# A change to a kernel

A Trainium2 kernel in raw Bass. Each change is traced through the code before it is run; then its result is given, and at the end why.

## The inputs

From the reference program:

~~~python
D_MODEL = 1024
BATCH = 1
SEQ = 512
DEPTH = 2
N_MIXERS = 2
N_RET_LAYERS = (DEPTH + 1) // 2
N_GDN_LAYERS = DEPTH // 2
RET_HEADS = 4
RET_QK_DIM = D_MODEL // RET_HEADS
RET_V_DIM = 2 * D_MODEL // RET_HEADS
RET_QK_W = RET_HEADS * RET_QK_DIM
RET_V_W = RET_HEADS * RET_V_DIM
RET_IN_W = 2 * RET_QK_W + 2 * RET_V_W
RET_CHUNK = 128
ROPE_BASE = 10000.0
GDN_HEADS = 8
GDN_K_DIM = D_MODEL // GDN_HEADS
GDN_V_DIM = D_MODEL // GDN_HEADS
GDN_QK_W = GDN_HEADS * GDN_K_DIM
GDN_V_W = GDN_HEADS * GDN_V_DIM
GDN_CONV_CH = 2 * GDN_QK_W + GDN_V_W
GDN_IN_W = GDN_CONV_CH + GDN_V_W + 2 * GDN_HEADS
GDN_CHUNK = 64
CONV_WIDTH = 4
D_FF = 4 * D_MODEL
EPS = 1e-6
kernel_name = "hybrid_retention_gated_deltanet_trunk"
_drawn_inputs = setup_inputs
def setup_inputs(seed: int = 0) -> dict:
    key = jax.random.key(seed)
    ks = jax.random.split(key, 16)
    nr, nd = N_RET_LAYERS, N_GDN_LAYERS
    nrm = jax.random.normal
    x = nrm(ks[0], (BATCH, SEQ, D_MODEL), jnp.float32)
    norm_gains = 1.0 + 0.02 * nrm(ks[1], (DEPTH, 4, D_MODEL), jnp.float32)
    ret_w_in = nrm(ks[2], (nr, D_MODEL, RET_IN_W), jnp.float32) * D_MODEL ** -0.5
    ret_gn_gain = 1.0 + 0.02 * nrm(ks[3], (nr, RET_V_W), jnp.float32)
    ret_w_out = nrm(ks[4], (nr, RET_V_W, D_MODEL), jnp.float32) * RET_V_W ** -0.5
    gdn_w_in = nrm(ks[5], (nd, D_MODEL, GDN_IN_W), jnp.float32) * D_MODEL ** -0.5
    gdn_conv_w = nrm(ks[6], (nd, CONV_WIDTH, GDN_CONV_CH), jnp.float32) * CONV_WIDTH ** -0.5
    gdn_a_log = jnp.log(jax.random.uniform(ks[7], (nd, GDN_HEADS), jnp.float32, 1.0, 16.0))
    dt = jnp.exp(jax.random.uniform(ks[8], (nd, GDN_HEADS), jnp.float32,
                                    float(np.log(1e-3)), float(np.log(1e-1))))
    gdn_dt_bias = dt + jnp.log(-jnp.expm1(-dt))
    gdn_norm_gain = 1.0 + 0.02 * nrm(ks[9], (nd, GDN_V_DIM), jnp.float32)
    gdn_w_out = nrm(ks[10], (nd, GDN_V_W, D_MODEL), jnp.float32) * GDN_V_W ** -0.5
    mlp_w_up = nrm(ks[11], (DEPTH, D_MODEL, D_FF), jnp.float32) * D_MODEL ** -0.5
    mlp_w_down = nrm(ks[12], (DEPTH, D_FF, D_MODEL), jnp.float32) * D_FF ** -0.5
    return {"x": x, "norm_gains": norm_gains,
            "ret_w_in": ret_w_in, "ret_gn_gain": ret_gn_gain, "ret_w_out": ret_w_out,
            "gdn_w_in": gdn_w_in, "gdn_conv_w": gdn_conv_w, "gdn_a_log": gdn_a_log,
            "gdn_dt_bias": gdn_dt_bias, "gdn_norm_gain": gdn_norm_gain, "gdn_w_out": gdn_w_out,
            "mlp_w_up": mlp_w_up, "mlp_w_down": mlp_w_down}
def setup_inputs(seed=0):
    import zlib
    import numpy as np
    out = dict(_drawn_inputs(seed))
    spreads = {}
    factors = {}
    for name, (base, spread) in spreads.items():
        noise = np.random.default_rng([zlib.crc32(name.encode()), seed]).standard_normal(out[name].shape)
        drawn = base * np.exp(spread * noise) if base else spread * noise
        out[name] = __import__('jax').numpy.asarray(drawn.astype(out[name].dtype))
    for name, factor in factors.items():
        out[name] = (out[name] * factor).astype(out[name].dtype)
    return out
~~~

## The kernel

This version passes the check below. Parts that the changes do not touch are left out, as marked.

~~~python
from contextlib import ExitStack
import numpy as np
import concourse.bass as bass
from concourse import mybir
F32 = mybir.dt.float32
F32R = mybir.dt.float32r
U8 = mybir.dt.uint8
BF16 = mybir.dt.bfloat16
ALU = mybir.AluOpType
ACT = mybir.ActivationFunctionType
AX = mybir.AxisListType
P = 128
D = 1024
T = 512
KT = D // P
TT = T // P
# ... lines 17 to 22 left out
CONV = 4
UNITS = GH * TT
BLOCK = 32
CK = 4
GC = 512
HALF_TILES = FF // 2 // P
def shape_constants():
    half = RQK // 2
    inv_freq = (np.float32(10000.0) ** (-np.arange(half, dtype=np.float32) / np.float32(half))).astype(np.float32)
    angle = (np.arange(T, dtype=np.float32)[None, :] * inv_freq[:, None]).astype(np.float32)
    rope = np.stack([np.cos(angle), np.sin(angle)], axis=1).astype(np.float32)
    gap = np.arange(T)[None, :] - np.arange(P)[:, None]
# ... lines 35 to 41 left out
    return {"rope": rope, "decay": decay, "square": square}
class Plan:
# ... lines 44 to 50 left out
    def tile(self, name, shape, dtype, at=None):
        size = int(np.prod(shape[1:])) * {U8: 1, BF16: 2}.get(dtype, 4)
        if at is None:
            at = self.place(size)
        return self.nc.alloc_sbuf_tensor_at(name, list(shape), dtype, offset=at)
def hybrid_trunk(nc, x, norm_gains, ret_w_in, ret_gn_gain, ret_w_out, gdn_w_in, gdn_conv_w, gdn_a_log,
                 gdn_dt_bias, gdn_norm_gain, gdn_w_out, mlp_w_up, mlp_w_down, rope_c, decay_c, square_c,
                 out):
    plan = Plan(nc)
    KB = 1024
    resid = plan.tile("resid", [P, TT, D], F32)
    act_at = plan.place(32 * KB)
    act_hi = plan.tile("act_hi", [P, KT, T], F32R, act_at)
    act_lo = plan.tile("act_lo", [P, KT, T], F32R, act_at + 16 * KB)
    w_raw = plan.tile("w_raw", [P, 2, CK, GC], F32)
    w_hi = plan.tile("w_hi", [P, 2, CK, GC], F32R)
    w_lo = plan.tile("w_lo", [P, 2, CK, GC], F32R)
    gains_at = plan.place(8 * KB)
    gains = plan.tile("gains", [P, 2, D], F32, gains_at)
# ... lines 70 to 74 left out
    SS_MIX, ROOT_MIX, SS_RES, ROOT_RES, NEWTON, RSTD_MIX, RSTD_RES, EPS_COL, SS_HALF, HALF_EPS = \
        0, 1, 2, 3, 4, 7, 8, 9, 10, 11
    eps = stat[:, EPS_COL, 0:1]
    big_at = plan.place(0)
    def big(name, shape, dtype, kb):
        made = plan.tile(name, shape, dtype, big_at + int(kb * KB))
        size = int(np.prod(shape[1:])) * {U8: 1, BF16: 2}.get(dtype, 4)
        assert big_at + int(kb * KB) + size <= nc.sbuf_usable_end
# ... lines 83 to 88 stand in the diff
    rope_tmp = big("rope_tmp", [P, 4, T], F32, 64)
    rope = big("rope", [P, 2, T], F32, 72)
    score = plan.tile("score", [P, 2, TT, T], F32, act_at)
    decay = plan.tile("decay", [P, RH, T], F32, act_at + 16 * KB)
    bn = plan.tile("bn", [P, RH * TT, 16], F32, act_at + 24 * KB)
    centred = plan.tile("centred", [P, 3, RV], F32, act_at + 26 * KB)
    BN_MEAN, BN_VAR, BN_ROOT, BN_NEWTON, BN_RSTD = 6, 7, 8, 9, 12
    y_hi = big("y_hi", [P, VT, T], F32R, 0)
    y_lo = big("y_lo", [P, VT, T], F32R, 32)
    hid_hi = big("hid_hi", [P, HALF_TILES, T], F32R, 0)
    hid_lo = big("hid_lo", [P, HALF_TILES, T], F32R, 32)
    relu = big("relu", [P, 4, T], F32, 64)
    side_hi = [big(f"side_hi{n}", [P, CK, GC], F32R, 8 * n) for n in range(4)]
    side_lo = [big(f"side_lo{n}", [P, CK, GC], F32R, 32 + 8 * n) for n in range(4)]
    HI = [w_hi[:, 0, :, :], w_hi[:, 1, :, :]] + [t[:, :, :] for t in side_hi]
    LO = [w_lo[:, 0, :, :], w_lo[:, 1, :, :]] + [t[:, :, :] for t in side_lo]
    TAIL_SLOTS = (0, 1, 0, 2)
    HEAD_SLOTS = [(0, 1, 4, 5), (0, 1, 3, 4), (0, 1, 3, 4), (0, 1, 4, 5)]
    relu_sq = big("relu_sq", [P, 4, T], F32, 72)
    gk = big("gk", [P, GH, T], F32, 0)
    gv = big("gv", [P, GH, T], F32, 16)
    gq = big("gq", [P, GH, T], F32, 32)
    gz = big("gz", [P, 2, TT, GC], F32, 48)
    neg_l_t = big("neg_l_t", [P, UNITS, P], F32, 64)
    k_tok = [plan.tile("k_tok0", [P, UNITS // 2, P], F32, gains_at), big("k_tok1", [P, UNITS // 2, P], F32, 64)]
    x_in = big("x_in", [P, GH, P], F32, 72)
    o_in = big("o_in", [P, GH, P], F32, 76)
    block_l = big("block_l", [P, BLOCK, BLOCK], F32, 56)
    block_tmp = big("block_tmp", [P, BLOCK, BLOCK], F32, 60)
    attn = big("attn", [P, UNITS, P], F32, 80)
    go_hi = big("go_hi", [P, KT, T], F32R, 0)
    go_lo = big("go_lo", [P, KT, T], F32R, 32)
    ba_hi = big("ba_hi", [P, KT, P], F32R, 32)
    ba_lo = big("ba_lo", [P, KT, P], F32R, 36)
    ba_t = big("ba_t", [P, T], F32, 56)
    ba_cols = big("ba_cols", [P, TT, 2 * GH], F32, 58)
    conv_rows = big("conv_rows", [CONV * 3 * KT, P], F32, 59)
    ba_raw = big("ba_raw", [P, KT, 2 * GH], F32, 96.25)
    col = big("col", [P, 13, UNITS], F32, 96.25)
    (BETA, G, NEG_GCUM, EXP_G, EXP_TOT, EXP_REST, SS_K, SS_Q, R_K, N_K, R_Q, S_U, S_V) = range(13)
    EXP_G_Q = SS_Q
    z_gain = big("z_gain", [P, P], F32, 97.875)
    conv_w = big("conv_w", [P, CONV, 3 * KT], F32, 98.875)
    head_rows = big("head_rows", [P, 4, GH], F32, 99.25)
    g_rows = big("g_rows", [UNITS, P], F32, 62)
# ... lines 134 to 145 left out
    on = plan.tile("on", [P, TT, 6, GH], F32, dump_at)
    tall = lambda b: b[:, :].rearrange("p (k t) -> p k t", k=4)
    count = [0, 0, 0]
    def take(groups, chunks):
        was = tuple(count)
        for n, more in enumerate((groups, groups * chunks, groups * (chunks - 1))):
            count[n] += more
        return was
    def take_mlp():
        return [(take(4, 2), take(2, 4)) for _ in range(2)]
    RET_QK, RET_V, RET_G, RET_OUT = take(4, 2), take(4, 2), take(4, 2), take(2, 4)
    MLP = [take_mlp()]
    GDN_K, GDN_V, GDN_Q, GDN_Z, GDN_OUT = (take(2, 2) for _ in range(5))
# ... lines 159 to 161 left out
    NEXT_GROUP = [0, MLP[0][0][0][0], GDN_K[0], MLP[1][0][0][0], count[0]]
    GAIN_ROWS = [(None, (0, 0)), ((0, 1), (0, 2)), ((0, 3), (1, 0)), ((1, 1), (1, 2)), ((1, 3), None)]
    GAINS_LANDED = [16, 48, 80, 112, 128]
    with ExitStack() as ctx:
        bank = [ctx.enter_context(nc.psum_tensor(f"bank{n}", [P, T], F32)) for n in range(8)]
        sems = {}
        def sem(name):
            if name not in sems:
                sems[name] = ctx.enter_context(nc.semaphore(name))
            return sems[name]
        NEAR, FAR = slice(0, P // 2), slice(P // 2, P)
        QUARTERS = [slice(n * BLOCK, (n + 1) * BLOCK) for n in range(P // BLOCK)]
        Q_BANK = (2, 3, 4, 5, 6, 7, 4, 5)
        def batch_units(batch):
            return slice(batch * UNITS // 2, (batch + 1) * UNITS // 2)
        def small_cells(i):
            return slice(i * BLOCK, (i + 1) * BLOCK)
        def pair_cells(i):
            return slice(i * 2 * BLOCK, (i + 1) * 2 * BLOCK)
# ... lines 181 to 193 left out
            def link(self, ins):
                self.n += 1
                ins.then_inc(self.sem, 1)
                self.eng.wait_ge(self.sem, self.n)
        w_landed = [sem("w_landed0"), sem("w_landed1")]
        w_high = sem("w_high")
        w_ready = sem("w_ready")
        chunk_used = sem("chunk_used")
        bank_full = sem("bank_full")
        emptied = sem("emptied")
        block = ctx.enter_context(nc.Block())
        @block.sync
        def _(sp):
            def stream(start, groups, w, chunks, col0=0):
                c0 = start[1]
                rows = w.rearrange("(k p) n -> p k n", p=P)
                def load(g, j, cols):
                    if c0 or not isinstance(g, int):
                        sp.wait_ge(w_ready, g * (2 * chunks) + 2 * (c0 + j - 1))
# ... lines 213 to 223 stand in the diff
            def stream_mlp(layer):
                for half, (up, down) in enumerate(MLP[layer]):
                    stream(up, 4, mlp_w_up[layer], 2, half * FF // 2)
                    stream(down, 2, mlp_w_down[layer, half * FF // 2:(half + 1) * FF // 2, :], 4)
            stream(RET_QK, 12, ret_w_in[0], 2)
            stream(RET_OUT, 2, ret_w_out[0], 4)
            sp.dma_start(ba_raw[:, :, :], gdn_w_in[0].rearrange("(k p) n -> p k n", p=P)[:, :, 4 * D:GDN_IN])\
# ... lines 231 to 236 left out
            for m in range(TT):
                sp.wait_ge(sem("residual_low"), 3 * TT + m + 1)
                sp.dma_start(out[0, m * P:(m + 1) * P, 0:GC], resid[:, m, 0:GC]).then_inc(sem("stored"), 16)
                sp.wait_ge(sem("residual_done"), 3 * TT + m + 1)
                sp.dma_start(out[0, m * P:(m + 1) * P, GC:D], resid[:, m, GC:D]).then_inc(sem("stored"), 16)
            sp.wait_ge(sem("stored"), 16 * 2 * TT)
        @block.gpsimd
        def _(pool):
            def low_part(raw, before, slot, pieces=1):
                for half in range(2):
                    pool.wait_ge(w_high, before + (half + 1))
# ... lines 248 to 254 stand in the diff
                with pool.Fori(first // 2, last // 2) as i:
# ... lines 256 to 262 stand in the diff
                    low_side(c + j, HEAD_SLOTS[b][j])
            def norm_share(b):
                for m in range(2):
                    if b:
                        pool.wait_ge(sem("residual_done"), TT * (b - 1) + m + 1)
                        pool.wait_ge(sem("acts_transposed"), TT * (b - 1) + m + 3)
                    else:
                        pool.wait_ge(sem(f"x_landed{m}"), 16)
                    pool.wait_ge(sem("gains_landed"), GAINS_LANDED[b])
# ... lines 272 to 277 stand in the diff
            for n in range(RH * TT):
                h, m = n // TT, n % TT
                pool.wait_ge(sem("y_centred"), n + 1)
                y = gate[:, m, h * RV:(h + 1) * RV]
                nc.gpsimd.tensor_tensor(y, y, centred[:, n % 3, :], ALU.mult).then_inc(sem("y_gated"), 1)
            low_parts(RET_OUT[1] + 2, FIRST_CHUNK[1] - 2)
# ... lines 284 to 326 left out
            low_part(0, 2 * GDN_OUT[1], 0)
            pool.wait_ge(emptied, 4 * GDN_OUT[0])
# ... lines 329 to 333 left out
            low_part(1, 2 * GDN_OUT[1] + 2, 1)
# ... lines 335 to 353 left out
        def _(pe):
# ... lines 355 to 358 left out
            def part(c, j, parity, chunks, m, features_out, a_hi, a_lo, tokens=slice(0, T), fresh=False, slot=None):
                hi, lo = HI[j % 2 if slot is None else slot], LO[j % 2 if slot is None else slot]
                mm = slice(m * P, (m + 1) * P)
                dst = bank[4 * parity + m][:, tokens] if features_out else bank[4 * parity + m][:, :]
                for kt in range(CK):
                    if fresh and kt % (CK // 2) == 0:
                        pe.wait_ge(w_ready, c * 2 + (2 * j + 1 + kt // (CK // 2)))
                    k = j * CK + kt
                    ends = (k == 0, k == chunks * CK - 1)
                    if features_out:
                        done = three(dst, hi[:, kt, mm], lo[:, kt, mm], a_hi[:, k, tokens], a_lo[:, k, tokens], *ends)
                    else:
                        done = three(dst, a_hi[:, k, mm], a_lo[:, k, mm], hi[:, kt, :], lo[:, kt, :], *ends)
                return done
            def group(c, parity, chunks, features_out, a_hi, a_lo, aside={}, tiles=None):
                for j in range(chunks):
                    if tiles is not None:
                        pe.wait_ge(tiles[0], tiles[1] + CK * (j + 1))
                    for m in range(4):
                        done = part(c, j, parity, chunks, m, features_out, a_hi, a_lo, fresh=m == 0)
                        if j == chunks - 1:
                            done.then_inc(bank_full, 1)
                        elif m == 3:
# ... lines 382 to 384 left out
            def turn_tile(b, m):
                if b and m < 2:
                    pe.wait_ge(emptied, 4 * (NEXT_GROUP[b] - 1))
                pe.wait_ge(sem("normed"), TT * b + m + 1)
# ... lines 389 to 392 left out
                for k in range(KT):
                    done = pe.transpose(turned(m, k), normed[:, m % 2, k * P:(k + 1) * P], ident)
                done.then_inc(sem("acts_transposed"), 1)
            def last_group(norm, start, a_hi, a_lo):
                g0, c0, _ = start
                c = c0 + 2
                pe.wait_ge(emptied, 4 * g0)
                for m, j in ((0, 0), (1, 0), (0, 1), (1, 1), (2, 0), (3, 0), (2, 1), (3, 1)):
# ... lines 401 to 405 left out
                    elif m == 3:
                        done.then_inc(chunk_used, 1)
            def tail(norm, start, a_hi, a_lo):
                g0, c0, _ = start
                c = c0 + 4
                def one(m, j):
                    done = part(c, j, 1, 4, m, False, a_hi, a_lo, fresh=m == 0, slot=TAIL_SLOTS[j])
                    if j == 3:
                        done.then_inc(bank_full, 1)
                    elif m == 3:
                        done.then_inc(chunk_used, 1)
                pe.wait_ge(emptied, 4 * g0)
# ... lines 418 to 433 left out
            def groups(start, n, chunks, features_out, a_hi, a_lo):
                g0, c0, _ = start
                if g0:
                    pe.wait_ge(emptied, 4 * (g0 - 1))
                def pair(i):
                    group(i * (2 * chunks) + c0, 0, chunks, features_out, a_hi, a_lo)
                    if g0 or i:
                        pe.wait_ge(emptied, i * 8 + 4 * g0)
                    group(i * (2 * chunks) + (c0 + chunks), 1, chunks, features_out, a_hi, a_lo)
                if n == 2 or not g0:
                    for i in range(n // 2):
                        if i:
                            pe.wait_ge(emptied, i * 8 + 4 * (g0 - 1))
                        pair(i)
                    return
# ... lines 449 to 454 stand in the diff
                early, late = slice(0, 2 * P), slice(2 * P, T)
# ... lines 456 to 465 stand in the diff
                if b:
                    pe.wait_ge(emptied, 4 * NEXT_GROUP[b])
                for j in range(2):
                    for m in range(4):
                        part(c + 2, j, 1, 2, m, True, act_hi, act_lo, early, fresh=m == 0, slot=slots[2 + j])
                    if j == 0:
# ... lines 472 to 475 left out
                for g in range(2):
                    for j in range(2):
                        for m in range(4):
                            done = part(c + 2 * g, j, g, 2, m, True, act_hi, act_lo, late, slot=slots[2 * g + j])
# ... lines 480 to 485 left out
            def rest(start, n):
                g0, c0, _ = start
                for i in range(2, n):
                    pe.wait_ge(emptied, 4 * (g0 + i - 1))
                    group(c0 + 2 * i, i % 2, 2, True, act_hi, act_lo)
            def retention():
                pe.wait_ge(emptied, 4 * (RET_OUT[0] - 1))
                pe.wait_ge(sem("roped"), KT)
                def scores(h):
                    for i in range(TT):
                        if h:
                            pe.wait_ge(sem("decayed"), TT * (h - 1) + i + 1)
                        for d in range(2):
                            done = pe.matmul(bank[i][:, 0:T - i * P], qk_t[:, KT + 2 * h + d, i * P:(i + 1) * P],
                                             qk_t[:, 2 * h + d, i * P:T], start=d == 0, stop=d == 1)
                        done.then_inc(sem("scored"), 1)
                scores(0)
                for h in range(RH):
                    if h + 1 < RH:
                        scores(h + 1)
                    pe.wait_ge(emptied, 4 * RET_OUT[0])
# ... lines 507 to 530 left out
            def first_ret_out():
                turns = {(0, 0): (6, 8), (0, 2): (8, 12), (1, 0): (12, 16)}
                for j in range(4):
                    for m in range(TT):
# ... lines 535 to 538 left out
                        elif m == 3:
# ... lines 540 to 542 left out
            def mlp(layer):
                for half, (up, down) in enumerate(MLP[layer]):
                    if half:
                        groups(up, 4, 2, True, act_hi, act_lo)
# ... lines 547 to 549 left out
                    g0, c0, _ = down
                    pe.wait_ge(emptied, 4 * (g0 - 1))
                    group(c0, 0, 4, False, hid_hi, hid_lo, tiles=(sem("hid_low"), HALF_TILES * (2 * layer + half)))
                    if half:
                        tail(2 * layer + 2, down, hid_hi, hid_lo)
                    else:
                        pe.wait_ge(emptied, 4 * g0)
# ... lines 557 to 559 left out
            def drained(gi):
# ... lines 561 to 567 left out
                if gi == 5:
                    pe.wait_ge(sem("kq_squared"), 2 * GH)
                    pe.wait_ge(emptied, 4 * GDN_Z[0])
# ... lines 571 to 574 left out
            def turn_k(first):
                pe.wait_ge(emptied, 4 * GDN_V[0])
# ... lines 577 to 583 left out
            def turn_q(first):
                pe.wait_ge(emptied, 4 * GDN_Z[0])
# ... lines 586 to 590 left out
            def turn_v(first):
                pe.wait_ge(emptied, 4 * (GDN_Q[0] + 1))
# ... lines 593 to 609 left out
            def q_products(first, last):
                for h in range(first, last):
                    if h >= 6:
                        pe.wait_ge(sem("unit_scaled"), h - 3)
                    elif h >= 2:
                        pe.wait_ge(emptied, 4 * (GDN_OUT[0] - 1) + h - 1)
                    products(h, Q_BANK[h], gq).then_inc(sem("unit_prods"), 1)
            def triangles(first):
# ... lines 618 to 620 left out
                for i in range(2):
                    if first % 4 == 0:
                        pe.wait_ge(emptied, 4 * (g - 1) + 2 * i + 2)
                    b = (0 if first < 4 else 4) + 2 * i
                    products(first + i, b + 1, gk).then_inc(sem("tri_prods"), 1)
            def delta_projections():
                g0, c0, _ = GDN_K
                def beta_a():
                    pe.wait_ge(sem("ba_low"), 1)
                    for half in range(2):
                        tokens = slice(2 * half * P, 2 * (half + 1) * P)
# ... lines 632 to 635 left out
                def small_ones():
# ... lines 637 to 641 left out
                    rows = CONV * 3 * KT
# ... lines 643 to 646 left out
                for gi, (start, features_out, aside) in enumerate((
# ... lines 648 to 654 left out
                    pe.wait_ge(emptied, 4 * (start[0] + p - 1))
                    drained(gi)
                    group(start[1] + 2 * p, p, 2, features_out, act_hi, act_lo, aside)
            def delta_rule():
# ... lines 659 to 729 left out
                def cols(r):
                    return slice(r * P, (r + 1) * P)
# ... lines 732 to 804 left out
            def first_gdn_out():
                c = GDN_OUT[1]
                for m, j in ((0, 0), (1, 0), (2, 0), (0, 1), (3, 0), (1, 1), (2, 1), (3, 1)):
                    if m >= 2:
                        pe.wait_ge(sem("o_out"), 2 * TT)
                    pe.wait_ge(sem("o_low"), 2 * TT if m == 3 else 2 * (m + 1))
                    if (m, j) == (0, 1):
                        turn_out(TT - 1)
                    done = part(c, j, 0, 2, m, False, go_hi, go_lo, fresh=m == 0)
                    if j:
# ... lines 815 to 820 stand in the diff
            groups(RET_V, 8, 2, False, act_hi, act_lo)
            retention()
            first_ret_out()
            tail(1, RET_OUT, y_hi, y_lo)
            mlp(0)
            delta_projections()
            delta_rule()
            first_gdn_out()
            last_group(3, GDN_OUT, go_hi, go_lo)
            mlp(1)
        @block.scalar
        def _(act):
            chain = Chain(act, "act_step")
# ... lines 834 to 844 stand in the diff
                    act.wait_ge(w_landed[j % 2], i * (8 * chunks) + 16 * ((c0 + j) // 2 + 1))
                    if j == 1:
                        if g0 or not isinstance(i, int) or i:
                            act.wait_ge(bank_full, i * 4 + 4 * g0)
                    else:
                        act.wait_ge(chunk_used, i * (chunks - 1) + (u0 + j - 1))
                    high(j % 2)
            def empty(start, i, p, m, dst, func=ACT.Copy):
                act.wait_ge(bank_full, i * 4 + (4 * start[0] + m + 1))
                act.activation(dst, bank[4 * p + m][:, :], func).then_inc(emptied, 1)
            def load_gains(b):
                for n, row in enumerate(GAIN_ROWS[b]):
                    if row is not None:
                        act.dma_start(gains[:, n, :], norm_gains[row[0], row[1], :].partition_broadcast(P))\
                            .then_inc(sem("gains_landed"), 16)
# ... lines 860 to 864 left out
            def tail_splits(start):
                g0, c0, u0 = start
                act.wait_ge(chunk_used, u0 + 3 + 1)
                split_one(c0 + 4 + 2, TAIL_SLOTS[2])
                split_one(c0 + 4 + 3, TAIL_SLOTS[3])
            def half_squares(b):
                for m in range(TT):
                    act.wait_ge(emptied, 4 * (NEXT_GROUP[b] - 2) + m + 1)
                    act.activation(dump[:, 0:GC], mix[:, m, 0:GC], ACT.Square, accum_out=stat[:, SS_HALF, m:m + 1])\
                        .then_inc(sem("half_squared"), 1)
                    act.wait_ge(sem("half_squared"), TT * (b - 1) + m + 1)
            def mix_root(b, m):
                if b == 0:
                    return
                act.wait_ge(emptied, 4 * (NEXT_GROUP[b] - 1) + m + 1)
                sum_squares(mix[:, m, GC:2 * GC], m, SS_MIX)
                act.wait_ge(sem("half_eps_made"), TT * b)
                root(m, SS_MIX, ROOT_MIX, stat[:, HALF_EPS, m:m + 1], "mix_rooted")
            def resid_root(b, m):
                if b:
                    act.wait_ge(sem("residual_done"), TT * (b - 1) + m + 1)
                else:
                    act.wait_ge(sem(f"x_landed{m}"), 16)
                sum_squares(resid[:, m, :], m, SS_RES)
                root(m, SS_RES, ROOT_RES, eps, "resid_rooted")
            def norm_share(b, m):
                act.wait_ge(sem("share_gained"), 2 * b + m + 1)
                act.wait_ge(sem("rstd_made"), TT * b + m + 1)
                share = normed[:, m, GC:2 * GC]
                act.activation(share, share, ACT.Copy, scale=stat[:, RSTD_RES, m:m + 1])\
                    .then_inc(sem("normed_share"), 1)
            def high_acts(b, m):
                act.wait_ge(sem("acts_transposed"), TT * b + m + 1)
                for first, n, src in turned_pieces(m):
                    done = act.activation(act_hi[:, first:first + n, m * P:(m + 1) * P], src, ACT.Copy)
                    if (first + n) % 4 == 0:
                        done.then_inc(sem("act_high"), 1)
            def head_splits(b, first, last):
                c = FIRST_CHUNK[b]
                for j in range(first, last):
                    split_one(c + j, HEAD_SLOTS[b][j])
            def third_split(start):
                g0, c0, u0 = start
                act.wait_ge(chunk_used, u0 + 1)
                split_one(c0 + 4, 0)
            def norms(b, ready):
# ... lines 911 to 913 left out
                if b:
                    norm_share(b, 0)
                    resid_root(b, 1)
                else:
                    resid_root(b, 1)
                    norm_share(b, 0)
# ... lines 920 to 928 stand in the diff
                head_splits(b, 1, 2)
                mix_root(b, 3)
                resid_root(b, 2)
                if b == 2:
                    act.wait_ge(bank_full, 4 * NEXT_GROUP[b])
                head_splits(b, 2, 3)
                resid_root(b, 3)
# ... lines 936 to 947 stand in the diff
                .then_inc(sem("gn_gain_landed"), 16)
            third_split(RET_QK)
            for i in range(4):
                if i == 1:
                    act.wait_ge(bank_full, 4)
                    split_one(5, 1)
                elif i:
# ... lines 955 to 957 left out
            with act.Fori(0, 2) as i2:
                for p in range(2):
                    i = i2 * 2 + p
                    splits(RET_V, i, 2)
                    for m in range(4):
                        empty(RET_V, i, p, m, v_tm[:, m, bass.ds(i * GC, GC)])
            act.wait_ge(sem("roped"), KT)
            with act.Fori(0, 2) as i2:
                for p in range(2):
                    i = i2 * 2 + p
                    splits(RET_G, i, 2)
                    for m in range(4):
                        empty(RET_G, i, p, m, gate[:, m, bass.ds(i * GC, GC)], ACT.Silu)
            act.dma_start(decay[:, :, :], decay_c).then_inc(sem("decay_landed"), 16)
            act.wait_ge(sem("gate_gained"), 4 * TT)
            load_gains(1)
# ... lines 974 to 982 left out
            def scale_y(n):
# ... lines 984 to 987 left out
                act.activation(y, y, ACT.Copy, scale=bn[:, n, BN_RSTD:BN_RSTD + 1]).then_inc(sem("y_scaled"), 1)
            def high_y(first, last):
                for n in range(first, last):
                    h, m = n // TT, n % TT
                    act.wait_ge(sem("y_transposed"), n + 1)
                    act.activation(y_hi[:, 4 * h:4 * h + 4, m * P:(m + 1) * P], tall(y_bank(n)), ACT.Copy)\
# ... lines 994 to 1007 left out
            def mlp(layer):
                def up_group(i, p):
                    if half or isinstance(i, int) and i > 2:
                        splits(up, i, 2)
                    elif i == 1:
                        act.wait_ge(bank_full, 4 * up[0] + 4)
                        split_one(up[1] + 5, 1)
                    elif i == 2:
# ... lines 1016 to 1019 left out
                for half, (up, down) in enumerate(MLP[layer]):
                    if half:
                        with act.Fori(0, 2) as i2:
# ... lines 1023 to 1029 left out
                    if half == 0:
                        for m in range(TT):
                            empty(down, 0, 0, m, mix[:, m, 0:GC])
# ... lines 1033 to 1043 left out
            act.wait_ge(sem("normed"), 2 * TT)
# ... lines 1045 to 1049 left out
            act.dma_start(z_gain[:, :], gdn_norm_gain[0].partition_broadcast(P)).then_inc(sem("rows_landed"), 16)
            act.dma_start(head_rows[:, 0, :], gdn_dt_bias[0].partition_broadcast(P)).then_inc(sem("rows_landed"), 16)
            act.dma_start(head_rows[:, 1, :], gdn_a_log[0].partition_broadcast(P)).then_inc(sem("rows_landed"), 16)
            act.wait_ge(sem("ba_cleared"), 1)
            act.wait_ge(sem("ba_landed"), 16)
            act.activation(ba_hi[:, :, 0:2 * GH], ba_raw[:, :, :], ACT.Copy).then_inc(sem("ba_high"), 1)
# ... lines 1056 to 1067 left out
            def silu(gi):
                for m in range(4):
                    act.wait_ge(emptied, 4 * (order[gi // 2][0][0] + gi % 2) + m + 1)
# ... lines 1071 to 1104 left out
            for gi in range(8):
# ... lines 1106 to 1111 left out
                elif gi == 0:
# ... lines 1113 to 1116 left out
                    rows = CONV * 3 * KT
                    act.activation(conv_w[:, :, :].rearrange("p j k -> p (j k)"), bank[5][:, 2 * P:2 * P + rows],
                                   ACT.Copy).then_inc(sem("small_out"), 1)
# ... lines 1120 to 1141 left out
                if gi == 2:
                    act.wait_ge(sem("g_summed"), 1)
                    act.activation(g_rows[:, :], bank[7][0:UNITS, P:2 * P], ACT.Copy).then_inc(sem("g_rows_out"), 1)
# ... lines 1145 to 1153 left out
                if gi == 2:
                    act.wait_ge(sem("g_kept"), 16)
                    act.dma_start(attn[:, :, :].rearrange("p u t -> p (u t)"),
                                  g_spread.rearrange("u t -> (u t)").partition_broadcast(P)).then_inc(sem("g_spread"), 16)
# ... lines 1158 to 1208 left out
            def high_out(n):
                act.wait_ge(sem("o_turned"), n + 1)
                for half in range(2):
                    act.activation(go_hi[:, 4 * half:4 * half + 4, n * P:(n + 1) * P], tall(bank[4 + half]),
                                   ACT.Copy).then_inc(sem("o_high"), 1)
# ... lines 1214 to 1224 left out
            def scaled_heads(dst, b, q, n, column, done):
                for r in range(4):
                    h = 4 * q + r
                    u = h * TT + n
                    last = act.activation(dst[:, h, :], bank[b][:, r * P:(r + 1) * P], ACT.Copy,
# ... lines 1230 to 1245 left out
            load_gains(3)
# ... lines 1247 to 1252 left out
            act.wait_ge(sem("normed"), 4 * TT)
            act.wait_ge(sem("normed_share"), 8)
            load_gains(4)
            mlp(1)
        @block.vector
        def _(dve):
            chain = Chain(dve, "dve_step")
            link = chain.link
            def inv_root(x, root, temp, out_, scale=1.0, add=EPS, sign=1):
                t = [temp(n) for n in range(3)]
                dve.tensor_scalar(t[0], x, scale, add, ALU.mult, ALU.add)
                link(dve.reciprocal(t[1], root))
                if x.shape[-1] == 1:
                    link(dve.tensor_scalar(t[2], t[0], t[1], t[1], ALU.mult, ALU.mult))
                    link(dve.tensor_scalar(t[2], t[2], -0.5 * sign, 1.5 * sign, ALU.mult, ALU.add))
# ... lines 1268 to 1270 left out
                link(dve.tensor_scalar(t[2], t[2], -0.5, 1.5, ALU.mult, ALU.add))
                return dve.tensor_tensor(out_, t[1], t[2], ALU.mult)
            def col_of(n, m):
                return stat[:, n, m:m + 1]
            def first_half(b, more):
                g0 = NEXT_GROUP[b] - 2
                dve.wait_ge(sem("gains_landed"), GAINS_LANDED[b])
                dve.wait_ge(emptied, 4 * g0)
                for m in range(TT):
                    take_out(b, 0, m, more)
                for m in range(TT):
                    dve.wait_ge(sem("half_squared"), TT * (b - 1) + m + 1)
                    dve.tensor_scalar(col_of(HALF_EPS, m), col_of(SS_HALF, m), 1.0 / D, EPS, ALU.mult, ALU.add)\
                        .then_inc(sem("half_eps_made"), 1)
                    dve.tensor_tensor(mix[:, m, 0:GC], mix[:, m, 0:GC], gains[:, 0, 0:GC], ALU.mult)\
                        .then_inc(sem("half_gained"), 1)
            def take_out(b, p, m, more):
                dve.wait_ge(bank_full, 4 * (NEXT_GROUP[b] - 2 + p) + m + 1)
                dst = mix[:, m, p * GC:(p + 1) * GC]
                if more:
                    dve.tensor_tensor(dst, dst, bank[4 * p + m][:, :], ALU.add).then_inc(emptied, 1)
                else:
                    dve.tensor_copy(dst, bank[4 * p + m][:, :]).then_inc(emptied, 1)
            def mix_rstd(b, m):
                dve.wait_ge(sem("mix_rooted"), TT * (b - 1) + m + 1)
                link(inv_root(col_of(SS_MIX, m), col_of(ROOT_MIX, m), lambda n: col_of(NEWTON + n, m),
                              col_of(RSTD_MIX, m), 1.0 / D, col_of(HALF_EPS, m)))
            def add_mix(b, m):
                dve.wait_ge(sem("half_gained"), TT * b)
                low, high = slice(0, GC), slice(GC, 2 * GC)
                dve.scalar_tensor_tensor(resid[:, m, low], mix[:, m, low], col_of(RSTD_MIX, m), resid[:, m, low],
                                         ALU.mult, ALU.add).then_inc(sem("residual_low"), 1)
                link(dve.scalar_tensor_tensor(mix[:, m, high], mix[:, m, high], col_of(RSTD_MIX, m), gains[:, 0, high],
                                              ALU.mult, ALU.mult))
                dve.tensor_tensor(resid[:, m, high], resid[:, m, high], mix[:, m, high], ALU.add)\
                    .then_inc(sem("residual_done"), 1)
            def norm_tile(b, m):
                if b:
                    dve.wait_ge(sem("residual_done"), TT * (b - 1) + m + 1)
                dve.wait_ge(sem("resid_rooted"), TT * b + m + 1)
                inv_root(col_of(SS_RES, m), col_of(ROOT_RES, m), lambda n: col_of(NEWTON + n, m),
                         col_of(RSTD_RES, m), 1.0 / D).then_inc(sem("rstd_made"), 1)
                dve.wait_ge(sem("rstd_made"), TT * b + m + 1)
                if m >= 2:
# ... lines 1315 to 1323 stand in the diff
                        dve.wait_ge(sem("act_high"), 2 * (TT * b + m) + first // 4 + 1)
                    where = (slice(None), slice(first, first + n), slice(m * P, (m + 1) * P))
                    done = dve.tensor_tensor(act_lo[where], src, act_hi[where].bitcast(F32), ALU.subtract)
# ... lines 1327 to 1359 stand in the diff
            dve.wait_ge(sem("rope_landed"), 16)
            cos, sin = rope[:, 0, :], rope[:, 1, :]
            for n in range(KT):
                dve.wait_ge(emptied, 2 * n + 2)
                x1, x2 = qk_t[:, 2 * n, :], qk_t[:, 2 * n + 1, :]
                dve.tensor_tensor(rope_tmp[:, 0, :], x1, cos, ALU.mult)
# ... lines 1366 to 1369 left out
                dve.tensor_tensor(x2, rope_tmp[:, 2, :], rope_tmp[:, 3, :], ALU.add).then_inc(sem("roped"), 1)
                dve.wait_ge(sem("roped"), n + 1)
            dve.wait_ge(sem("gn_gain_landed"), 16)
            with dve.Fori(0, 4) as i:
                for m in range(TT):
                    dve.wait_ge(emptied, i * 4 + (4 * RET_G[0] + m + 1))
                    g = gate[:, m, bass.ds(i * GC, GC)]
                    dve.tensor_tensor(g, g, gains[:, :, :].rearrange("p a n -> p (a n)")[:, bass.ds(i * GC, GC)],
# ... lines 1378 to 1380 left out
            def decayed(h):
                for i in range(TT):
# ... lines 1383 to 1385 left out
                    dve.tensor_tensor(score[:, h % 2, i, i * P:T], bank[i][:, 0:T - i * P],
                                      decay[:, h, 0:T - i * P], ALU.mult).then_inc(sem("decayed"), 1)
# ... lines 1388 to 1392 left out
            def low_y(first, last):
                for n in range(first, last):
                    h, m = n // TT, n % TT
                    dve.wait_ge(sem("y_high"), n + 1)
                    where = (slice(None), slice(4 * h, 4 * h + 4), slice(m * P, (m + 1) * P))
# ... lines 1398 to 1414 left out
            def mlp(layer):
                for half, (up, down) in enumerate(MLP[layer]):
                    base = HALF_TILES * (2 * layer + half)
                    with dve.Fori(0, 4) as i:
                        for m in range(4):
                            dve.wait_ge(emptied, i * 4 + (4 * up[0] + m + 1))
# ... lines 1421 to 1448 left out
            def columns_between():
                dve.wait_ge(sem("cols_b"), 2)
                dve.tensor_scalar(ct[:, 5, :], ct[:, 3, :], 1.0, None, ALU.add).then_inc(sem("cols_c"), 1)
# ... lines 1452 to 1472 left out
            def convolve(gi):
                start, dest, tile0 = order[gi // 2]
                p = gi % 2
                for m in range(4):
# ... lines 1477 to 1484 left out
                    step.then_inc(emptied, 1)
# ... lines 1486 to 1686 left out
~~~

## The check

Each version is built for the chip and then run in the instruction-level simulator with its race detector on. The run must end, and the outputs must be finite and agree with the reference within bounds. A version can fail by a data race, a semaphore race, a deadlock, NaN or inf, wrong values, a read of memory that it has not written, or a refusal by the build. The simulator fills memory that was never written with NaN and refuses most reads of bytes that still belong to an earlier tile. The race detector takes semaphore waits and drains, with what follows from them, as order. Queue order serves between TensorE's matmuls and transposes, except in the row-tile case below; on another engine it does not order a compute instruction's write after an earlier compute instruction's read, whatever the distance. It also counts as data races, when nothing orders them, two engines on one PSUM bank and 32-partition quadrant, reads included; two matmuls from different row tiles of one tiling mode into one bank and quadrant; and two Pool instructions in which different Q7 cores both read or both write the same 16 partitions, the cores being counted from each operand's start partition. A wait on an engine's compute instruction covers its earlier compute instructions. Most reads of SBUF or PSUM bytes last written under another tensor's name are refused, padding included.

## Change 1, to the kernel above

~~~diff
--- before.py
+++ after.py
@@ -83,6 +83,9 @@
         return made
     normed = big("normed", [P, 2, D], F32, 64)
     mix = big("mix", [P, TT, D], F32, 80)
+    warm = big("warm", [P, P + T], BF16, 0)
+    raw_side = [big(f"raw_side{n}", [P, CK, GC], F32, 80 + 8 * n) for n in range(2)]
+    RAW = [w_raw[:, 0, :, :], w_raw[:, 1, :, :]] + [t[:, :, :] for t in raw_side]
     qk_t = big("qk_t", [P, 2 * KT, T], F32, 0)
     v_tm = big("v_tm", [P, TT, 2 * D], F32, 32)
     gate = big("gate", [P, TT, 2 * D], F32, 64)
@@ -213,11 +216,17 @@
                     sp.dma_start(w_raw[:, j % 2, :, :], rows[:, j * CK:(j + 1) * CK, cols])\
                         .then_inc(w_landed[j % 2], 16)
                 if c0 == 0:
+                    sp.dma_start(resid[:, 0, :], x[0, 0:P, :]).then_inc(sem("x_landed0"), 16)
+                    sp.dma_start(gains[:, 1, :], norm_gains[0, 0, :].partition_broadcast(P))\
+                        .then_inc(sem("gains_landed"), 16)
+                    load(0, 0, slice(col0, col0 + GC))
+                    load(0, 1, slice(col0, col0 + GC))
+                    for m in (2, 3):
+                        sp.dma_start(resid[:, m, :], x[0, m * P:(m + 1) * P, :]).then_inc(sem(f"x_landed{m}"), 16)
                     for j in range(2):
-                        for m in (2 * j, 2 * j + 1):
-                            sp.dma_start(resid[:, m, :], x[0, m * P:(m + 1) * P, :]).then_inc(sem(f"x_landed{m}"), 16)
-                        load(0, j, slice(col0, col0 + GC))
-                with sp.Fori(0 if c0 else 1, groups) as g:
+                        sp.dma_start(raw_side[j][:, :, :], rows[:, j * CK:(j + 1) * CK, GC:2 * GC])\
+                            .then_inc(w_landed[j], 16)
+                with sp.Fori(0 if c0 else 2, groups) as g:
                     cols = bass.ds(sp.snap(g * GC + col0), GC)
                     for j in range(chunks):
                         load(g, j, cols)
@@ -248,7 +257,7 @@
                     for n in range(pieces):
                         k = half * CK // 2 + n
                         kt = slice(k, k + CK // 2 // pieces)
-                        done = nc.gpsimd.tensor_tensor(LO[slot][:, kt, :], w_raw[:, raw, kt, :],
+                        done = nc.gpsimd.tensor_tensor(LO[slot][:, kt, :], RAW[raw][:, kt, :],
                                                        HI[slot][:, kt, :].bitcast(F32), ALU.subtract)
                     done.then_inc(w_ready, 1)
             def low_parts(first, last):
@@ -256,7 +265,7 @@
                     for s in range(2):
                         low_part(s, i * 4 + 2 * s, s)
             def low_side(c, slot, pieces=1):
-                low_part(c % 2, 2 * c, slot, pieces)
+                low_part(c if c < 4 else c % 2, 2 * c, slot, pieces)
             def low_head(b):
                 c = FIRST_CHUNK[b]
                 for j in (0, 1, 2, 3):
@@ -272,6 +281,7 @@
                     share = normed[:, m, GC:2 * GC]
                     nc.gpsimd.tensor_tensor(share, resid[:, m, GC:2 * GC], gains[:, 1, GC:2 * GC], ALU.mult)\
                         .then_inc(sem("share_gained"), 1)
+            pool.memset(warm[:, :], 0.0).then_inc(sem("warm_cleared"), 1)
             norm_share(0)
             low_head(0)
             low_parts(4, RET_OUT[1] + 2)
@@ -449,6 +459,24 @@
                 with pe.Fori(0, n // 2) as i:
                     pair(i)
                     pe.wait_ge(emptied, i * 8 + 4 * (g0 + 1))
+            def warm_up(n):
+                for _ in range(n):
+                    pe.matmul(bank[7][:, :], warm[:, 0:P], warm[:, P:P + T], start=True, stop=True)
+            def first_chunk(tokens):
+                hi, lo = HI[0], LO[0]
+                for m in range(4):
+                    mm = slice(m * P, (m + 1) * P)
+                    for kt in range(CK):
+                        if m == 0 and kt % (CK // 2) == 0:
+                            pe.wait_ge(w_high, kt // (CK // 2) + 1)
+                        pe.matmul(bank[m][:, tokens], hi[:, kt, mm], act_hi[:, kt, tokens], start=kt == 0, stop=False)
+                        pe.matmul(bank[m][:, tokens], hi[:, kt, mm], act_lo[:, kt, tokens], start=False, stop=False)
+                for m in range(4):
+                    mm = slice(m * P, (m + 1) * P)
+                    for kt in range(CK):
+                        if m == 0 and kt % (CK // 2) == 0:
+                            pe.wait_ge(w_ready, kt // (CK // 2) + 1)
+                        pe.matmul(bank[m][:, tokens], lo[:, kt, mm], act_hi[:, kt, tokens], start=False, stop=False)
             def begin(b, between=None, within=None):
                 c = FIRST_CHUNK[b]
                 slots = HEAD_SLOTS[b]
@@ -456,10 +484,14 @@
                 if b == 0:
                     turn_tile(b, 0)
                     turn_tile(b, 1)
+                    warm_up(8)
                 elif b == 3:
                     turn_tile(b, 1)
                 pe.wait_ge(sem("act_low"), 2 * (TT * b + 2))
                 for j in range(2):
+                    if b == 0 and j == 0:
+                        first_chunk(early)
+                        continue
                     for m in range(4):
                         part(c, j, 0, 2, m, True, act_hi, act_lo, early, fresh=m == 0, slot=slots[j])
                 turn_tile(b, 2)
@@ -815,6 +847,8 @@
                         done.then_inc(bank_full, 1)
                     elif m == 3:
                         done.then_inc(chunk_used, 1)
+            pe.wait_ge(sem("warm_cleared"), 1)
+            warm_up(26)
             pe.wait_ge(sem("const_landed"), 16)
             begin(0)
             rest(RET_QK, 4)
@@ -834,11 +868,11 @@
             def high(raw, slot=None):
                 for half in range(2):
                     kt = slice(half * CK // 2, (half + 1) * CK // 2)
-                    act.activation(HI[raw if slot is None else slot][:, kt, :], w_raw[:, raw, kt, :], ACT.Copy)\
+                    act.activation(HI[raw if slot is None else slot][:, kt, :], RAW[raw][:, kt, :], ACT.Copy)\
                         .then_inc(w_high, 1)
             def split_one(c, slot):
                 act.wait_ge(w_landed[c % 2], 16 * (c // 2 + 1))
-                high(c % 2, slot)
+                high(c if c < 4 else c % 2, slot)
             def splits(start, i, chunks, first=1, last=None):
                 g0, c0, u0 = start
                 for j in range(first, (last or chunks) + 1):
@@ -920,9 +954,16 @@
                 norm_share(b, 1)
                 if b:
                     act.wait_ge(chunk_used, ready)
-                head_splits(b, 0, 1)
-                high_acts(b, 0)
-                high_acts(b, 1)
+                if b:
+                    head_splits(b, 0, 1)
+                    high_acts(b, 0)
+                    high_acts(b, 1)
+                else:
+                    act.wait_ge(w_landed[0], 16)
+                    for m in range(2):
+                        high_acts(0, m)
+                        kt = slice(m * CK // 2, (m + 1) * CK // 2)
+                        act.activation(HI[0][:, kt, :], w_raw[:, 0, kt, :], ACT.Copy).then_inc(w_high, 1)
                 mix_root(b, 2)
                 if b == 3:
                     act.wait_ge(bank_full, 4 * NEXT_GROUP[b])
@@ -936,12 +977,12 @@
                 head_splits(b, 3, 4)
                 high_acts(b, 2)
                 high_acts(b, 3)
-            load_gains(0)
+            act.dma_start(resid[:, 1, :], x[0, P:2 * P, :]).then_inc(sem("x_landed1"), 16)
             act.dma_start(square[:, :, :], square_c).then_inc(sem("const_landed"), 16)
-            act.dma_start(rope[:, :, :], rope_c).then_inc(sem("rope_landed"), 16)
             act.wait_ge(sem("eps_set"), 1)
             chain.link(act.activation(stat[:, ROOT_MIX, 0:1], eps, ACT.Sqrt))
             norms(0, 0)
+            act.dma_start(rope[:, :, :], rope_c).then_inc(sem("rope_landed"), 16)
             act.wait_ge(sem("normed"), TT)
             act.wait_ge(sem("normed_share"), 2)
             act.dma_start(gains[:, :, :].rearrange("p a n -> p (a n)"), ret_gn_gain[0].partition_broadcast(P))\
@@ -1315,9 +1356,23 @@
                     dve.wait_ge(sem("acts_transposed"), TT * b + m - 1)
                 elif b:
                     dve.wait_ge(sem("acts_transposed"), TT * (b - 1) + m + 3)
+                if b == 0:
+                    dve.wait_ge(sem("gains_landed"), GAINS_LANDED[0])
                 cols = slice(0, GC if m < 2 else D)
                 dve.scalar_tensor_tensor(normed[:, m % 2, cols], resid[:, m, cols], col_of(RSTD_RES, m),
                                          gains[:, 1, cols], ALU.mult, ALU.mult).then_inc(sem("normed"), 1)
+            def last_tile(m):
+                low, high = slice(0, GC), slice(GC, 2 * GC)
+                take_out(4, 1, m, True)
+                dve.wait_ge(emptied, 4 * (NEXT_GROUP[4] - 1) + m + 1)
+                gained = normed[:, m % 2, high]
+                link(dve.tensor_tensor(gained, mix[:, m, high], gains[:, 0, high], ALU.mult))
+                mix_rstd(4, m)
+                dve.wait_ge(sem("half_gained"), TT * 4)
+                dve.scalar_tensor_tensor(resid[:, m, low], mix[:, m, low], col_of(RSTD_MIX, m), resid[:, m, low],
+                                         ALU.mult, ALU.add).then_inc(sem("residual_low"), 1)
+                dve.scalar_tensor_tensor(resid[:, m, high], gained, col_of(RSTD_MIX, m), resid[:, m, high],
+                                         ALU.mult, ALU.add).then_inc(sem("residual_done"), 1)
             def low_acts(b, m):
                 for first, n, src in turned_pieces(m):
                     if first % 4 == 0:
@@ -1327,33 +1382,33 @@
                     if (first + n) % 4 == 0:
                         done.then_inc(sem("act_low"), 1)
             def norms(b, more=False):
-                if b == 0:
-                    dve.wait_ge(sem("gains_landed"), GAINS_LANDED[0])
-                else:
+                if b == 4:
+                    for m in range(TT):
+                        last_tile(m)
+                elif b:
                     take_out(b, 1, 0, more)
                     mix_rstd(b, 0)
                     take_out(b, 1, 1, more)
                     add_mix(b, 0)
                     mix_rstd(b, 1)
                     add_mix(b, 1)
-                if b < 4:
-                    norm_tile(b, 0)
-                    norm_tile(b, 1)
+                if b == 4:
+                    return
+                norm_tile(b, 0)
+                norm_tile(b, 1)
                 if b:
                     take_out(b, 1, 2, more)
-                if b < 4:
-                    low_acts(b, 0)
-                    low_acts(b, 1)
+                low_acts(b, 0)
+                low_acts(b, 1)
                 if b:
                     take_out(b, 1, 3, more)
                     for m in (2, 3):
                         mix_rstd(b, m)
                         add_mix(b, m)
-                if b < 4:
-                    norm_tile(b, 2)
-                    norm_tile(b, 3)
-                    low_acts(b, 2)
-                    low_acts(b, 3)
+                norm_tile(b, 2)
+                norm_tile(b, 3)
+                low_acts(b, 2)
+                low_acts(b, 3)
             dve.memset(stat[:, :, :], EPS).then_inc(sem("eps_set"), 1)
             dve.wait_ge(sem("eps_set"), 1)
             norms(0)
~~~

### Trace

1. The diff, in order.
 - `warm`: BF16 `[P, 640]`, 1280 bytes at big offset 0. `raw_side0/1`: 8 KiB each, at 80 and 88 KiB. `RAW` has four entries.
 - SP: the first loads are reordered. Group 1 (chunks 2 and 3) goes to `raw_side` with no wait, incrementing `w_landed[j]`, and the loop starts at 2.
 - Pool: `low_part` reads `RAW[raw]`; `low_side` picks `c` below 4; `warm` is cleared.
 - PE: `warm_up` on bank 7; `first_chunk` on banks 0 to 3.
 - ACT: `high` and `split_one` use `RAW`; chunk 0 is split between the `high_acts`; resid tile 1 is loaded here and rope later.
 - DVE: a gains wait in `norm_tile`; `last_tile` for b == 4, with `normed` as scratch; `norms` regrouped.

2. Does `warm` collide with anything live? `HEAD_SLOTS[0]` is (0, 1, 4, 5). Slots 4 and 5 are `side_hi2/3` at 16 to 32 KiB and `side_lo2/3` at 48 to 64 KiB. The next writer at offset 0 is `qk_t`, drained by ACT after `bank_full`, which follows PE's warm reads. Pool clears all 640 columns, and PE waits `warm_cleared` >= 1. Both operands are BF16 in SBUF and the output is 512 fp32 columns, one bank. Closed.

3. Does the second `warm_up(8)` overwrite transposed data in bank 7? The `turned` lines are left out. For b > 0, tiles 0 and 1 wait `emptied, 4 * (NEXT_GROUP[b] - 1)`, which frees only the parity-0 banks 0 to 3. Two tiles of 1024 columns fill exactly those four banks. The first parts on banks 0 to 3 then wait `act_low`, which matches that placement. So bank 7 appears free at that point, and its later PE writes are in queue order.

4. Does `first_chunk` keep accumulation right? For m = 0..3, `start` is set at kt 0 only. Two hi products per kt follow, then the lo products with start False, into the same columns 0:256 of bank m. Each bank has one group, so no other start clears its bits in between. Chunk 1 goes on through `part` with k = 4..7 and start False. PE waits `w_high` 1 and 2 before hi halves, and `w_ready` 1 and 2 before lo halves. ACT makes exactly those two `w_high` increments in its else branch, and Pool makes the two `w_ready` ones. Counts agree.

5. Slot reuse by the streamed loop: g = 2, j = 0 waits `w_ready` >= 2*4 + 2*(0-1) = 6, so chunks 0 to 2 are consumed before chunk 4 enters `w_raw[0]`. j = 1 waits 8, so all four are consumed. For the last trip of the first stream, g = 11, j = 1 gives 44, two increments for each of chunks 0 to 21, so chunk 21, the prior tenant of `w_raw[1]`, is done. No overwrite there.

6. Who reads `raw_side`, and who overwrites it? ACT reads it in `split_one` for c = 2 and 3, and Pool reads it in `low_side` with raw = 2 and 3. `gate` and `mix` share those bytes, but are written after PE's use of those chunks, through `w_ready` then `bank_full`. The buffers themselves are ordered.

7. Does each wait on `w_landed` still name one transfer? In the old code chunk 2 was loaded by g = 1, j = 0, which waited `w_ready` >= 4 + 2*(0-1) = 2. That value needs Pool's low part of chunk 0, which needs `w_high` 2, which ACT gives only after passing `w_landed[0]` >= 16. So at most one transfer per semaphore was outstanding.

8. In the new code SP issues `load(0, 0)` (w_landed[0] += 16), `load(0, 1)` (w_landed[1] += 16), two x tiles, then `raw_side[0]` (w_landed[0] += 16) and `raw_side[1]` (w_landed[1] += 16). `load(0, ...)` has c0 == 0 and an int g, so it waits for nothing, and the `raw_side` loads have no wait either. Chunks 0 and 2 can be in flight together on `w_landed[0]`, and 1 and 3 on `w_landed[1]`.

9. ACT then runs `act.wait_ge(w_landed[0], 16)` and reads `w_raw[:, 0, ...]`. Can queue order on SP save it? The Trainium skill's DMA page says that completion is not FIFO per issuing engine, that each transfer's 16 is a sum of separate engine increments, and that two DMAs in flight sharing one semaphore can satisfy a wait before the first has landed. The value 16 can thus be made of a mixture, for example 15 from chunk 0 and 1 from chunk 2. The same holds for `split_one(1, 1)`, which waits `w_landed[1]` >= 16. The waits of 32 for chunks 2 and 3 take both transfers in full, so those are sound. This is an ambiguous wait, and the read of `w_raw[0]` depends on it.

10. `gains_landed`: SP's single 16 is the first; `load_gains(1)` follows ACT's waits on `normed` and `normed_share`, and DVE's wait stays at 16. `x_landed1` now comes from ACT alone. The rope load after `norms(0, 0)` still precedes DVE's `rope_landed` wait, and 72 to 76 KiB does not touch `normed` at 64 to 72. No fault there.

11. `last_tile`: does writing `normed[:, m % 2, high]` for m = 2 race with the read for m = 0? In between, m = 1 waits on DVE's own `emptied` increment, and a wait on an engine's compute instruction covers its earlier compute instructions. `relu` shares those bytes, but its users precede the down product's `bank_full`. `mix` high is now only read by both ACT and DVE after `emptied`. `mix_rstd` links before the two final updates. `residual_low` and `residual_done` still rise once per tile, so SP's stores at 13 to 16 are met. Ordered.

12. Deadlock: SP's startup loads wait for nothing; Pool's norm share needs only x and gains; PE needs `warm_cleared`, constants and `normed`. No cycle is seen in the printed lines.

13. Weighing: steps 2 to 6 and 10 to 12 close. Step 9 stands on the printed lines, and is met at startup: two unordered DMA increments can satisfy the waits for 16 on both `w_landed` semaphores. The data race on `w_raw` follows from it, but the wait itself is the first object at fault. The forecast is a semaphore race.

Verdict before the run: it fails with a semaphore race (chance of passing: 14 in 100).

### Result

The version failed with a semaphore race.

~~~text
SemaphoreRace: Activation (I-8017) waits for semaphore $100 w_landed0 >= 16, which can be met by SP (I-131) (incremented it to 16) and also by SP (I-135) (incremented it to 32): on hardware the wait may pass after either.
~~~

## Trying a fix

Step 9 holds: I-131 is `load(0, 0)`, I-135 the `raw_side[0]` load, both unordered on `w_landed0`; `w_landed1` has the same slip. Each second load must follow its first's landing. An SP wait supplies that; separate semaphores would shift every later `w_landed` count.

~~~diff
--- before.py
+++ after.py
@@ -225,4 +225,5 @@
                         sp.dma_start(resid[:, m, :], x[0, m * P:(m + 1) * P, :]).then_inc(sem(f"x_landed{m}"), 16)
                     for j in range(2):
+                        sp.wait_ge(w_landed[j], 16)
                         sp.dma_start(raw_side[j][:, :, :], rows[:, j * CK:(j + 1) * CK, GC:2 * GC])\
                             .then_inc(w_landed[j], 16)
~~~

Each `raw_side` increment now follows the full 16 that ACT's first wait counts, so that wait has one meaning; the totals of 32 and above stay. Chunk 4 still waits `w_ready` 6, after ACT passed 32. SP's new waits depend only on transfers already issued, so no deadlock arises. The remaining risk is a second fault in `last_tile`, `first_chunk` or lines left out, hidden behind the first message. Chance of passing: 77 in 100.

The patched version passed the check.

The run confirms that the patch cures the reported fault on `w_landed0` and leaves no race on `w_landed1` in the checker; the patched version was not run on a chip. It gives up an overlap: each `raw_side` load is held until its parity's group-0 load has landed, and SP holds `raw_side[1]` behind the wait for `raw_side[0]`. The prefetch ahead of the `w_ready` waits stays. The run showed none of the second faults that the forecast feared.

## Why change 1 failed

The deciding rule is in the Trainium skill's DMA page: completion is not FIFO per issuing engine, so a wait for the first transfer's 16 is unsafe while a second, unordered transfer on the same semaphore may be in flight. A later increment is safe when it is ordered after the wait, or after the increments that the wait counts. The old `w_ready` wait before chunk 2 supplied the first order; the wait in the patch supplies the second. By that page a chip can read part of chunk 0 before it lands; not run there.

The trace in hindsight. The forecast was right. Steps 7 to 9 decided it, and they hold. The message confirms the fault on `w_landed0`; the same ambiguity on `w_landed[1]` follows from the printed lines but is not named. Step 3 rested on left-out `turned` lines and ended on "appears free". Step 12 covered only the printed lines, and step 6 left out `attn`, which is placed on the same bytes as `raw_side`. The patched version keeps the warm-up, `raw_side`, `first_chunk` and `last_tile` lines, so its passing run settles those doubts for the checker.

To carry over. When a change prefetches a further DMA without the wait that used to hold it back, check whether its completion semaphore already has a transfer in flight; a wait for the first transfer's 16 then no longer names that transfer.
